# A change to a kernel

A Trainium2 kernel in raw Bass. Each change is traced through the code before it is run; then its result is given, and at the end why.

## The inputs

From the reference program:

~~~python
D_MODEL = 1024
BATCH = 1
SEQ = 256
DEPTH = 2
RET_HEADS = 4
RET_HEAD_DIM = D_MODEL // 8
D_RET = RET_HEADS * RET_HEAD_DIM
RET_CHUNK = 128
ROPE_BASE = 10000.0
POOL_WINDOWS = (2, 4, 8, 16)
POOL_GROUPS = 4
POOL_GROUP_DIM = D_MODEL // 8
D_POOL = POOL_GROUPS * POOL_GROUP_DIM
POOL_OUT_GROUP_DIM = D_MODEL // POOL_GROUPS
D_CONV = D_MODEL // 2
CONV_WIDTH = 31
D_FF = 2816
N_BRANCHES = 3
EPS = 1e-6
D_IN = 4 * D_RET + D_POOL + 2 * D_CONV + N_BRANCHES * D_MODEL
kernel_name = "hybrid_retention_pool_conformer_macaron"
_drawn_inputs = setup_inputs
def setup_inputs(seed: int = 0) -> dict:
    key = jax.random.key(seed)
    ks = jax.random.split(key, 24)
    f32 = jnp.float32
    L, D = DEPTH, D_MODEL
    def nrm(k, shape, scale):
        return jax.random.normal(k, shape, f32) * scale
    def gain(k, shape):
        return 1.0 + 0.05 * jax.random.normal(k, shape, f32)
    return {
        "x": jax.random.normal(ks[0], (BATCH, SEQ, D), f32),
        "positions": jnp.broadcast_to(jnp.arange(SEQ, dtype=jnp.int32)[None, :], (BATCH, SEQ)),
        "norm_ffn1": gain(ks[1], (L, D)),
        "w_ffn1_in": nrm(ks[2], (L, D, 2 * D_FF), D ** -0.5),
        "w_ffn1_out": nrm(ks[3], (L, D_FF, D), D_FF ** -0.5),
        "norm_mix": gain(ks[4], (L, D)),
        "w_in": nrm(ks[5], (L, D, D_IN), D ** -0.5),
        "gate_bias": nrm(ks[6], (L, N_BRANCHES * D), 0.02),
        "w_ret_out": nrm(ks[7], (L, D_RET, D), D_RET ** -0.5),
        "w_pool": nrm(ks[8], (L, POOL_GROUPS, POOL_GROUP_DIM, POOL_OUT_GROUP_DIM), POOL_GROUP_DIM ** -0.5),
        "pool_scale": gain(ks[9], (L, D)),
        "conv_w": nrm(ks[10], (L, CONV_WIDTH, D_CONV), CONV_WIDTH ** -0.5),
        "conv_b": nrm(ks[11], (L, D_CONV), 0.02),
        "conv_ln_g": gain(ks[12], (L, D_CONV)),
        "conv_ln_b": nrm(ks[13], (L, D_CONV), 0.02),
        "w_conv_out": nrm(ks[14], (L, D_CONV, D), D_CONV ** -0.5),
        "w_out": nrm(ks[15], (L, D, D), D ** -0.5),
        "norm_ffn2": gain(ks[16], (L, D)),
        "w_ffn2_in": nrm(ks[17], (L, D, 2 * D_FF), D ** -0.5),
        "w_ffn2_out": nrm(ks[18], (L, D_FF, D), D_FF ** -0.5),
        "norm_final": gain(ks[19], (D,)),
    }
def setup_inputs(seed=0):
    import zlib
    import numpy as np
    out = dict(_drawn_inputs(seed))
    spreads = {}
    factors = {'gate_bias': 8.0, 'conv_b': 3.251, 'conv_ln_b': 7.02}
    for name, (base, spread) in spreads.items():
        noise = np.random.default_rng([zlib.crc32(name.encode()), seed]).standard_normal(out[name].shape)
        drawn = base * np.exp(spread * noise) if base else spread * noise
        out[name] = __import__('jax').numpy.asarray(drawn.astype(out[name].dtype))
    for name, factor in factors.items():
        out[name] = (out[name] * factor).astype(out[name].dtype)
    return out
~~~

## The kernel

This version passes the check below. Parts that the changes do not touch are left out, as marked.

~~~python
from contextlib import ExitStack
import concourse.bass as bass
import numpy as np
from concourse import mybir
ALU = mybir.AluOpType
ACT = mybir.ActivationFunctionType
F32 = mybir.dt.float32
F32R = mybir.dt.float32r
BF16 = mybir.dt.bfloat16
I32 = mybir.dt.int32
U8 = mybir.dt.uint8
U16 = mybir.dt.uint16
P = 128
L = 2
D = 1024
S = 256
T = S // P
KT = D // P
F = 2816
FT = F // P
FB = F // 256
# ... lines 22 to 30 left out
OUT_CHUNKS = [list(range(4)), [4, 5]] + [list(range(k, k + 4)) for k in range(6, FT, 4)]
FFN_CHUNKS = FB + len(OUT_CHUNKS)
MIX = FFN_CHUNKS
(M_A, M_B, M_Q, M_K, M_V, M_G, M_P, M_GATE_POOL, _, M_POOL, M_GATE_RET, _, M_RET, M_GATE_CONV, _,
 M_CONV, M_OUT, _) = range(MIX, MIX + 18)
FFN2 = MIX + 18
CHUNKS = FFN2 + FFN_CHUNKS
HALVES = 2 * CHUNKS
# ... lines 39 to 71 left out
TWO_PI_PARTS.append(float(np.float32(_rest)))
ANGLES_READY = 1 + T + 2 + len(TWO_PI_PARTS) + 1
# ... lines 74 to 79 stand in the diff
    with ExitStack() as ctx:
        def sb(name, shape, dt=F32):
            return ctx.enter_context(nc.sbuf_tensor(name, shape, dt))
        def sem(name):
            return ctx.enter_context(nc.semaphore(name))
        x = sb("x", [P, T, D])
        xT_hi = sb("xT_hi", [P, KT, S], F32R)
        xT_lo = sb("xT_lo", [P, KT, S], F32R)
# ... lines 88 to 105 left out
        half_rs = sb("half_rs", [P, T])
# ... lines 107 to 133 left out
        h_planes = nc.alloc_sbuf_tensor_at("h_planes", [P, 2, 2, T, P], U16, offset=end[0])
        end[0] += 2048
# ... lines 136 to 141 stand in the diff
        qk = place("qk", [P, 2, T, NB])
        v = place("v", [P, T, NB])
# ... lines 144 to 169 left out
        x_landed = [[sem(f"x_landed{t}{c}") for c in (0, 1)] for t in range(T)]
# ... lines 171 to 185 left out
        mm_done = sem("mm_done")
        taken = [[sem(f"acc_taken{t}{b}") for b in (0, 1)] for t in range(T)]
# ... lines 188 to 193 stand in the diff
        h_turned = sem("h_turned")
        h_whole = sem("h_whole")
        silu_ready = sem("silu_ready")
# ... lines 197 to 241 left out
        USE_OF_BANK = {}
        TURN = {}
        uses = [[0, 0] for _ in range(T)]
        def gain(l, norm, k):
# ... lines 246 to 251 stand in the diff
            return slice(n * NB, (n + 1) * NB)
        def bank(name):
            return tr[:, TURN[name] % 2, :]
        def size(hf):
            return HALF_SIZE[hf // 2 % CHUNKS]
        def wait_half_used(e, hf):
            l, g, second = hf // HALVES, hf // 2 % CHUNKS, hf % 2
            if g == M_POOL:
                e.wait_ge(mm_done, PRODUCT[l, g, 1, second])
            elif second:
# ... lines 262 to 266 left out
        def wait_acc_taken(e, l, g, t, n=0):
            b, before = USE_OF_BANK[l, g, t, n]
            e.wait_ge(taken[t][b], before + 1)
        def wait_tr_full(e, name):
            e.wait_ge(tr_full, TURN[name] + 1)
        def wait_tr_taken(e, name):
            e.wait_ge(tr_taken[TURN[name] % 2], TURN[name] // 2 + 1)
        block = ctx.enter_context(nc.Block())
        @block.tensor
        def _(pe):
# ... lines 277 to 279 left out
            def wait_acc_free(l, g, t, n, b):
                before = uses[t][b]
                USE_OF_BANK[l, g, t, n] = b, before
                uses[t][b] += 1
                pe.wait_ge(taken[t][b], before)
            def wait_tr_free(name):
                k = len(TURN)
                TURN[name] = k
                pe.wait_ge(tr_taken[k % 2], k // 2)
# ... lines 289 to 296 left out
            def xT(k, t):
                return xT_hi[:, k, tokens(t)], xT_lo[:, k, tokens(t)]
            def in_block(l, g, t, norm=None, mid={}):
                b = IN_BANK[g]
                wait_acc_free(l, g, t, 0, b)
                for k in range(KT):
                    hf = l * HALVES + 2 * g + k // 4
                    if t == 0 and hf < 2 and k < KT - 1:
                        pe.wait_ge(first_lo, k + 1)
                    elif t == 0 and hf == 1:
                        pe.wait_ge(lo_split, 1)
# ... lines 308 to 314 stand in the diff
                        mm.then_inc(front_used, 1)
                    if k == KT - 1:
# ... lines 317 to 322 stand in the diff
                    b = out_bank(n)
                    closed = last or (l, g, t, n) == (L - 1, CHUNKS - 2, 1, 1)
                    if first:
                        wait_acc_free(l, use, t, n, b)
                    for i, k in enumerate(ks):
                        hf = l * HALVES + 2 * g + i // m
                        if t == 0 and n == 0 and i % m == 0:
                            pe.wait_ge(lo_split, hf)
                        mm = product(acc[:, t, b, :], lhs(k, t),
                                     weights(hf, i % m * D + n * NB, NB),
                                     first and i == 0, closed and i == len(ks) - 1)
                        if t == 1 and n == 1 and i == m - 1:
                            mm.then_inc(front_used, 1)
                        if i == len(ks) - 1 and (last or t == n == 1):
                            done(mm, (l, g, t, n if last else 0))
                        if (n, i) in mid:
                            mid[n, i]()
            def transpose4(name, sources):
                wait_tr_free(name)
# ... lines 342 to 355 stand in the diff
                transpose4(("m", l, t, c), [merged[:, t, c, i * P:(i + 1) * P] for i in range(4)])
            def turn_u(l, t):
                pe.wait_ge(u_ready, l * T + t + 1)
                transpose4(("u", l, t), [ua[:, t, c * P:(c + 1) * P] for c in range(CH)])
            def turn_y(l, t):
                pe.wait_ge(conv_step, (l + 1) * CH * TAPS)
                transpose4(("y", l, t), [y[:, c, tokens(t)] for c in range(CH)])
# ... lines 363 to 367 left out
            def hT(k, t):
# ... lines 369 to 394 stand in the diff
                    hf = l * HALVES + 2 * g + i // m
                    mm = product(acc[:, 1, out_bank(0), :], hT(k, 1), weights(hf, i % m * D, NB),
                                 False, i == len(ks) - 1)
                done(mm, (l, g, 1, 0))
                for part in (0, 1):
                    for i, k in enumerate(ks):
                        hf = l * HALVES + 2 * g + i // m
                        mm = product(ret[:, part, 0:256], hT(k, 1),
                                     weights(hf, i % m * D + NB + part * 256, 256),
                                     i == 0, i == len(ks) - 1)
                    done(mm, (l, g, 1, 1 + part))
# ... lines 406 to 441 left out
            def pool_product(l):
                for t in range(T):
                    for n in (0, 1):
                        b = out_bank(n)
                        hf = l * HALVES + 2 * M_POOL + n
# ... lines 447 to 450 left out
                        for grp in (2 * n, 2 * n + 1):
                            c = (grp - 2 * n) * 256
                            mm = product(acc[:, t, b, c:c + 256], side(grp, t),
# ... lines 454 to 464 stand in the diff
                in_block(l, M_K, 1)
                in_block(l, M_V, 0)
                in_block(l, M_V, 1)
                in_block(l, M_G, 0)
                in_block(l, M_G, 1)
                in_block(l, M_P, 0)
                in_block(l, M_P, 1, mid={3: lambda: scores(l, 0), 5: lambda: scores(l, 1)})
                in_block(l, M_GATE_POOL, 0, mid={3: lambda: inner(l, 0), 4: lambda: inner(l, 1),
# ... lines 473 to 486 left out
                in_block(l, M_GATE_CONV, 0)
                in_block(l, M_GATE_CONV, 1, mid={5: lambda: turn_y(l, 0), 7: lambda: turn_y(l, 1)})
                in_block(l, M_GATE_CONV + 1, 0)
                in_block(l, M_GATE_CONV + 1, 1, mid={2: lambda: turn_yn(l, 0),
                                                     3: lambda: turn_yn(l, 1)})
                pe.wait_ge(conv_lo_ready, l * 2 + 1)
                wide(l, M_CONV, M_CONV, 0, side, range(4), True, True,
                     {(0, 1): lambda: pe.wait_ge(conv_lo_ready, l * 2 + 2)})
                wide(l, M_CONV, M_CONV, 1, side, range(4), True, True,
                     {(0, 1): lambda: turn_merged(l, 0, 0), (1, 1): lambda: turn_merged(l, 0, 1)})
# ... lines 497 to 509 stand in the diff
                    nc.tensor.matmul(ret[:, 0, :], warm[:, 0:P], warm[:, 0:NB], start=True, stop=True)
# ... lines 511 to 519 stand in the diff
                mixer(l)
                ffn(l, 1, (l + 1, 0) if l + 1 < L else None)
        @block.sync
        def _(sp):
            def x_part(t, c):
                return x_in.rearrange("a (t p) d -> p (a t) d", p=P)[:, t, columns(c)]
            def turn_h(l, f, b):
                at = (2 * l + f) * FB + b
                sp.wait_ge(h_split, T * (at + 1))
                sp.wait_ge(h_whole, at)
# ... lines 530 to 535 stand in the diff
                if at >= T:
                    sp.wait_ge(qk_whole, at - T + 1)
                sp.dma_start_transpose(qkT_planes[:, t].rearrange("p a h n -> p (a h) n"),
                                       qk_planes[:, t].rearrange("p a h n -> p (a h n)")
                                       ).then_inc(qk_turned[t], 16)
            def turn_ret(l, t):
                sp.wait_ge(ret_split, l * T + t + 1)
                sp.dma_start_transpose(retT_planes[:, t].rearrange("p a h n -> p (a h) n"),
# ... lines 544 to 547 left out
            sp.dma_start(x[:, 0, columns(0)], x_part(0, 0)).then_inc(x_landed[0][0], 16)
            for i in range(4):
                sp.dma_start(raw[:, 0, columns(i)], half_in(0)[:, columns(i)]
                             ).then_inc(first_landed[i], 16)
            for i in (0, 1):
                s = slice(i * D, (i + 1) * D)
                sp.dma_start(raw[:, 1, s], half_in(1)[:, s]).then_inc(first_landed[4 + i], 16)
            for c in (0, 1):
                sp.dma_start(x[:, 1, columns(c)], x_part(1, c)).then_inc(x_landed[1][c], 16)
            for hf in range(2, ALL_HALVES):
                if hf >= RAWS:
                    wait_half_used(sp, hf - RAWS)
# ... lines 560 to 565 stand in the diff
                        turn_h(l, f, g - f * FFN2)
                for t in range(T):
                    if hf % HALVES == 2 * M_K + RAWS:
                        turn_qk(l, 0, t)
                    if hf % HALVES == 2 * M_V + RAWS:
                        turn_qk(l, 1, t)
                    if hf % HALVES == 2 * M_POOL + 1 + RAWS:
                        turn_ret(l, t)
            for t in range(T):
                sp.wait_ge(out_ready[1], t + 1)
                sp.dma_start(out.rearrange("a (t p) d -> p (a t) d", p=P)[:, t, columns(1)],
                             weighted[:, t, columns(1)]).then_inc(stored, 16)
            sp.wait_ge(stored, 16 * 2 * T)
        @block.scalar
        def _(act):
# ... lines 581 to 583 left out
            act.dma_start(x[:, 0, columns(1)], x_part(0, 1)).then_inc(x_landed[0][1], 16)
            nc.scalar.preload_act_table_set("silu_and_others")
            def cast(hf):
                if hf >= ALL_HALVES:
                    return
                n = size(hf)
                act.wait_ge(raw_landed[hf % RAWS], 16 * (hf // RAWS + (hf % RAWS > 1)))
                if hf // 2 % CHUNKS == M_POOL:
                    act.wait_ge(pool_scaled, 2 * (hf // HALVES) + hf % 2 + 1)
                if hf >= HIGHS:
                    wait_half_used(act, hf - HIGHS)
                nc.scalar.copy(w_hi[:, hf % HIGHS, 0:n], raw[:, hf % RAWS, 0:n]
                               ).then_inc(hi_split, 1)
            def cast_first(i):
                hf, s = i // 4, columns(i % 4)
                if i < 4:
                    act.wait_ge(first_landed[i], 16)
                elif i % 2 == 0:
# ... lines 602 to 623 stand in the diff
                nc.scalar.activation(squares[:], x[:, t, :], ACT.Square, scale=D ** -0.5,
                                     accum_out=meansq[:, t:t + 1]).then_inc(meansq_ready, 1)
            def split_h(l, f, b, t):
                at = (2 * l + f) * FB + b
                wait_acc_taken(act, l, f * FFN2 + b, t)
                act.wait_ge(h_turned, 16 * at)
                nc.scalar.copy(h_planes[:, :, :, t, :],
                               h[:, t, :].bitcast(U16).rearrange("p (k n a) -> p a k n", k=2, a=2)
                               ).then_inc(h_split, 1)
            def h_high(l, f, b):
                act.wait_ge(h_whole, (2 * l + f) * FB + b + 1)
                nc.scalar.copy(hT_hi[:, 2 * b:2 * b + 2, :], hT_whole[:]).then_inc(hT_hi_ready, 1)
            def silu(l, f, b, t):
                g = f * FFN2 + b
                if b == 0:
                    act.wait_ge(rs_ready, l * 6 + 4 * f + t + 1)
                else:
                    wait_acc_taken(act, l, g - 1, t)
# ... lines 642 to 679 stand in the diff
                    if i == 0:
                        split_h(l, f, FB - 1, 0)
# ... lines 682 to 692 stand in the diff
                nc.scalar.activation(dst, acc[:, t, b, :], func,
                                     scale=rs[:, t:t + 1] if scale is None else scale
                                     ).then_inc(taken[t][b], 1)
            def u_high(l, t):
                name = ("u", l, t)
                wait_tr_full(act, name)
                act.wait_ge(pad_zero, l + 1)
                nc.scalar.activation(uT[:, :, PAD + t * P:PAD + (t + 1) * P],
                                     bank(name).rearrange("p (c n) -> p c n", c=CH),
                                     ACT.Copy, scale=0.5).then_inc(tr_taken[TURN[name] % 2], 1)
# ... lines 703 to 731 left out
            def gate_tanh(l, br, n, t):
                wait_acc_taken(act, l, M_GATE[br] + n, t)
                z = gates[:, t, columns(n)]
                nc.scalar.activation(z, z, ACT.Tanh, scale=0.5).then_inc(gate_ready, 1)
# ... lines 736 to 747 left out
            def ln_apply(l, t):
                name = ("y", l, t)
                act.wait_ge(ln_shift_ready, l + 1)
                nc.scalar.activation(pin[:, t, :], bank(name), ACT.Identity,
                                     bias=ln_shift[:, t:t + 1], scale=ln_rstd[:, t:t + 1]
                                     ).then_inc(tr_taken[TURN[name] % 2], 1)
            def conv_silu(l, i):
# ... lines 755 to 762 left out
                a.then_inc(tr_taken[TURN[name] % 2], 1)
            def conv_high(l, i):
                wait_tr_taken(act, ("yn", l, i))
                nc.scalar.copy(sideT_hi[:, 2 * i:2 * i + 2, :],
                               ysilu[:, i, :].rearrange("p (k n) -> p k n", k=2)
                               ).then_inc(side_hi_ready, 1)
            def merged_high(l, t, c):
                name = ("m", l, t, c)
                wait_tr_full(act, name)
                nc.scalar.activation(xT_hi[:, 4 * c:4 * c + 4, tokens(t)],
                                     bank(name).rearrange("p (k n) -> p k n", k=4),
                                     ACT.Copy, scale=0.5).then_inc(x_hi_ready, 1)
# ... lines 775 to 789 stand in the diff
                u_high(l, 1)
                cast(ahead(M_Q) + 1)
                cast(ahead(M_K))
                split_qk(l, 0, 0)
                cast(ahead(M_K) + 1)
                split_qk(l, 0, 1)
                cast(ahead(M_V))
                take(l, M_V, 0, v[:, 0, :])
                split_qk(l, 1, 0)
                cast(ahead(M_V) + 1)
# ... lines 800 to 853 left out
                cast(ahead(M_GATE_CONV + 1) + 1)
                gate_tanh(l, CONV, 1, 0)
                gate_tanh(l, CONV, 1, 1)
                cast(ahead(M_CONV))
                merged_high(l, 0, 0)
                cast(ahead(M_CONV) + 1)
                merged_high(l, 0, 1)
# ... lines 861 to 868 stand in the diff
            cast_first(0)
            cast_first(1)
            x_high(0, 0, 0, 1)
# ... lines 872 to 886 left out
            def store(t):
# ... lines 888 to 892 left out
                act.dma_start(out.rearrange("a (t p) d -> p (a t) d", p=P)[:, t, columns(0)],
                              weighted[:, t, columns(0)]).then_inc(stored, 16)
            for n in (0, 1):
                wait_acc_taken(act, L - 1, FFN2 + FB, 0, n)
                last_square(0, columns(n), n)
            store(0)
            wait_acc_taken(act, L - 1, FFN2 + FB, 1, 0)
# ... lines 900 to 905 left out
        def _(dve):
# ... lines 907 to 910 left out
            def sub(hf):
                if hf >= ALL_HALVES:
                    return
                n = size(hf)
                dve.wait_ge(hi_split, hf)
                nc.vector.tensor_tensor(w_lo[:, hf % RAWS, 0:n], raw[:, hf % RAWS, 0:n],
                                        w_hi[:, hf % HIGHS, 0:n].bitcast(F32),
                                        ALU.subtract).then_inc(lo_split, 1)
# ... lines 919 to 926 left out
            def add_x(l, g, use, t, n, half):
                wait_product(dve, l, g, t, n)
                xs = x[:, t, columns(n)]
# ... lines 930 to 932 left out
            def add_next(l, norm, t, n):
                if l == 0 and norm == 0:
                    return
                if norm == 0:
                    add_x(l - 1, CHUNKS - 1, FFN2 + FB, t, n, True)
                elif norm == 1:
# ... lines 939 to 955 stand in the diff
                dve.wait_ge(hT_hi_ready, at)
                dve.wait_ge(hT_lo_ready, at)
                nc.vector.tensor_copy(
                    hT_whole[:].rearrange("p k n -> p (k n)").bitcast(U16)
                    .rearrange("p (m a) -> p a m", a=2), hT_planes[:]).then_inc(h_whole, 1)
            def h_low(l, f, b):
                dve.wait_ge(hT_hi_ready, (2 * l + f) * FB + b + 1)
                nc.vector.tensor_tensor(hT_lo[:, 2 * b:2 * b + 2, :], hT_whole[:],
                                        hT_hi[:, 2 * b:2 * b + 2, :].bitcast(F32),
                                        ALU.subtract).then_inc(hT_lo_ready, 1)
            def hidden(l, f, b, t):
# ... lines 967 to 1009 stand in the diff
                        h_merge(l, f, FB - 2 + i)
                    sub(hf - 1)
                    sub(hf)
                    if i < 2:
                        h_low(l, f, FB - 2 + i)
                    if i == 2 and l == 0 and f == 0:
                        angles()
# ... lines 1017 to 1023 stand in the diff
                setup[0] += 1
# ... lines 1025 to 1044 left out
            def gated_u(l, t):
                wait_acc_taken(dve, l, M_A, t)
                wait_acc_taken(dve, l, M_B, t)
                nc.vector.scalar_tensor_tensor(ua[:, t, :], ub[:, t, :], 1.0, ua[:, t, :],
                                               ALU.add, ALU.mult).then_inc(u_ready, 1)
            def rotary(l, i, t):
# ... lines 1051 to 1053 left out
                before = l * 2 * T + i * T + t
                wait_product(dve, l, g, t)
                if before:
                    dve.wait_ge(rot_ready, before)
# ... lines 1058 to 1070 left out
                dve.wait_ge(rot_step, 2 * before + 2)
# ... lines 1072 to 1110 left out
            def side_low(l, name, s, k, at):
                dve.wait_ge(side_hi_ready, l * 6 + at)
                nc.vector.tensor_tensor(sideT_lo[s], bank(name).rearrange("p (k n) -> p k n", k=k),
                                        sideT_hi[s].bitcast(F32), ALU.subtract
                                        ).then_inc(tr_taken[TURN[name] % 2], 1)
# ... lines 1116 to 1121 left out
            def decayed(l, hd):
# ... lines 1123 to 1132 left out
                nc.vector.tensor_tensor(st[:, hd % 2, S:S + P], bank(name)[:, S:S + P],
                                        decay[:, hd, 0:P], ALU.mult
                                        ).then_inc(tr_taken[TURN[name] % 2], 1)
# ... lines 1136 to 1165 left out
            def merged_low(l, t, c):
# ... lines 1167 to 1173 left out
                ).then_inc(tr_taken[TURN[name] % 2], 1)
            def ln_stat(l, t):
                name = ("y", l, t)
                wait_tr_full(dve, name)
                nc.vector.bn_stats(ln_stats[:, t, :], bank(name)).then_inc(ln_stats_ready, 1)
# ... lines 1179 to 1197 left out
            def mixer(l):
                def subs(g):
# ... lines 1200 to 1212 stand in the diff
                rotary(l, 0, 0)
                conv_taps(l, 4)
                rotary(l, 0, 1)
                subs(M_K)
# ... lines 1217 to 1219 left out
                subs(M_V)
                conv_taps(l, 15)
                subs(M_G)
# ... lines 1223 to 1277 left out
                subs(M_GATE_CONV + 1)
                gate_z(l, CONV, 1, 0)
                for i in (0, 1):
                    conv_low(l, i)
                gate_z(l, CONV, 1, 1)
# ... lines 1283 to 1297 stand in the diff
            sub_first(1)
            x_low(0, 0, 0, 1)
# ... lines 1300 to 1319 left out
            for n in (0, 1):
                add_next(L, 0, 0, n)
                wait_acc_taken(dve, L - 1, FFN2 + FB, 0, n)
# ... lines 1323 to 1326 left out
            wait_acc_taken(dve, L - 1, FFN2 + FB, 1, 0)
# ... lines 1328 to 1337 left out
        def _(pool):
            pool.wait_ge(constants_set, 4)
            def norm_factor(l, norm):
                for t in range(T):
                    at = l * 6 + 2 * NORM_AT[norm] + t + 1
                    pool.wait_ge(meansq_ready, at)
                    nc.gpsimd.tensor_tensor(meansq_eps[:, t:t + 1], meansq[:, t:t + 1],
                                            small[:, 1:2], ALU.add).then_inc(eps_added, 1)
                    pool.wait_ge(eps_added, at)
                    nc.gpsimd.tensor_tensor(rs[:, t:t + 1], meansq_eps[:, t:t + 1],
                                            small[:, 0:1], ALU.pow).then_inc(pow_done, 1)
                    pool.wait_ge(pow_done, at)
# ... lines 1350 to 1444 left out
    for g0, n in ((0, "1"), (FFN2, "2")):
# ... lines 1446 to 1449 left out
        for i, ks in enumerate(OUT_CHUNKS):
# ... lines 1451 to 1487 left out
~~~

## The check

Each version is built for the chip and then run in the instruction-level simulator with its race detector on. The run must end, and the outputs must be finite and agree with the reference within bounds. A version can fail by a data race, a semaphore race, a deadlock, NaN or inf, wrong values, a read of memory that it has not written, or a refusal by the build. The simulator fills memory that was never written with NaN and refuses most reads of bytes that still belong to an earlier tile.

## Change 1, to the kernel above

~~~diff
--- before.py
+++ after.py
@@ -74,6 +74,7 @@
 ROUND = 1.5 * 2.0 ** 23
 PI_BELOW = 3.1415925
 NORM_AT = {0: 0, 1: 1, 3: 2}
+SEAM = {key: i for i, key in enumerate([(0, 1), (0, 3), (1, 0), (1, 1), (1, 3)])}
 ADDS_BEFORE = {0: CHUNKS - 1, 1: MIX - 1, 3: FFN2 - 1}
 def trunk(nc, x_in, positions, weights_in, gate_bias, pool_scale, norm_final, params, ident_in,
           inv_freq_in, decay_in, band_in, out):
@@ -136,6 +137,9 @@
         hT_planes = nc.alloc_sbuf_tensor_at("hT_planes", [P, 2, 2 * T * P], U16, offset=end[0])
         end[0] += 2048
         hT_whole = place("hT_whole", [P, 2, S])
+        x_planes = h_planes[:].rearrange("p a k t n -> p a (k t) n")
+        xT_planes = hT_planes
+        x_whole = hT_whole[:].rearrange("p k n -> p (k n)").rearrange("p (k n) -> p k n", n=P)
         ffn_end, end[0] = end[0], arena_at
         ua = place("ua", [P, T, NB])
         ub = place("ub", [P, T, NB])
@@ -188,6 +192,10 @@
         tr_full = sem("tr_full")
         tr_taken = [sem(f"tr_taken{b}") for b in (0, 1)]
         x_hi_ready = sem("x_hi_ready")
+        x_lo_ready = sem("x_lo_ready")
+        x_split = sem("x_split")
+        x_turned = sem("x_turned")
+        x_joined = sem("x_joined")
         hT_hi_ready = sem("hT_hi_ready")
         hT_lo_ready = sem("hT_lo_ready")
         h_split = sem("h_split")
@@ -246,6 +254,8 @@
             if l == 0 and norm == 0:
                 return ident_gain[:, P + k:P + k + 1]
             return par[:, l, PAR_GAIN[norm] + k:PAR_GAIN[norm] + k + 1]
+        def piece(l, norm, t, c):
+            return 4 * SEAM[l, norm] + 2 * t + c
         def tokens(t):
             return slice(t * P, (t + 1) * P)
         def columns(n):
@@ -308,7 +318,10 @@
                     elif t == 0 and k % 4 == 0:
                         pe.wait_ge(lo_split, hf)
                     if norm is not None and k % 4 == 0:
-                        wait_tr_taken(pe, ("x", l, norm, t, k // 4))
+                        if (l, norm) in SEAM:
+                            pe.wait_ge(x_lo_ready, piece(l, norm, t, k // 4) + 1)
+                        else:
+                            wait_tr_taken(pe, ("x", l, norm, t, k // 4))
                     mm = product(acc[:, t, b, :], xT(k, t), weights(hf, k % 4 * NB, NB),
                                  k == 0, k == KT - 1)
                     if t == 1 and k == 3:
@@ -317,6 +330,11 @@
                         done(mm, (l, g, t, 0))
                     if k in mid:
                         mid[k]()
+            def two_blocks(l, g, norm, mid={}):
+                in_block(l, g, 0, norm)
+                in_block(l, g + 1, 0)
+                in_block(l, g, 1, norm, mid)
+                in_block(l, g + 1, 1)
             def wide(l, g, use, t, lhs, ks, first, last, mid={}):
                 m = len(ks) // 2
                 for n in (0, 1):
@@ -342,14 +360,9 @@
                 for i, s in enumerate(sources):
                     mm = nc.tensor.transpose(bank(name)[:, i * P:(i + 1) * P], s, ident)
                 mm.then_inc(tr_full, 1)
-            def turn_x(l, norm, t, c):
-                if l == 0 and norm == 0:
-                    pe.wait_ge(x_landed[t][c], 16)
-                elif norm == 0:
-                    wait_acc_taken(pe, l - 1, FFN2 + FB, t, c)
-                else:
-                    wait_acc_taken(pe, l, FB if norm == 1 else M_OUT, t, c)
-                transpose4(("x", l, norm, t, c),
+            def turn_first_x(t, c):
+                pe.wait_ge(x_landed[t][c], 16)
+                transpose4(("x", 0, 0, t, c),
                            [x[:, t, (4 * c + i) * P:(4 * c + i + 1) * P] for i in range(4)])
             def turn_merged(l, t, c):
                 pe.wait_ge(merged_all, l * 4 + 2 * t + c + 1)
@@ -369,26 +382,37 @@
                 return hT_hi[:, k, tokens(t)], hT_lo[:, k, tokens(t)]
             def ffn(l, f, after):
                 g0, norm = f * FFN2, 3 * f
-                in_block(l, g0, 0, norm, {3: lambda: turn_x(l, norm, 1, 0),
-                                          5: lambda: turn_x(l, norm, 1, 1)} if l + f == 0 else
-                         {1: lambda: turn_x(l, norm, 1, 0), 4: lambda: turn_x(l, norm, 1, 1)})
-                in_block(l, g0, 1, norm)
-                for b in range(1, FB):
+                if l + f == 0:
+                    in_block(l, g0, 0, norm, {3: lambda: turn_first_x(1, 0),
+                                              5: lambda: turn_first_x(1, 1)})
+                    in_block(l, g0, 1, norm)
+                    in_block(l, g0 + 1, 0)
+                    in_block(l, g0 + 1, 1)
+                else:
+                    two_blocks(l, g0, norm)
+                for b in range(2, FB):
                     in_block(l, g0 + b, 0)
                     in_block(l, g0 + b, 1)
                 final = len(OUT_CHUNKS) - 1
-                for i, ks in enumerate(OUT_CHUNKS):
-                    g = g0 + FB + i
-                    pe.wait_ge(hT_lo_ready, (2 * l + f) * FB + ks[-1] // 2 + 1)
-                    mid = {}
-                    if i == final and after:
-                        mid = {(0, 0): lambda: turn_x(*after, 0, 0),
-                               (0, 2): lambda: turn_x(*after, 0, 1)}
-                    wide(l, g, g0 + FB, 0, hT, ks, i == 0, i == final)
-                    if i == final and not after:
-                        last_products(l, g, ks)
+                def step(i, t):
+                    ks = OUT_CHUNKS[i]
+                    if t == 0:
+                        pe.wait_ge(hT_lo_ready, (2 * l + f) * FB + ks[-1] // 2 + 1)
+                    if i == final and t == 1 and not after:
+                        last_products(l, g0 + FB + i, ks)
                     else:
-                        wide(l, g, g0 + FB, 1, hT, ks, i == 0, i == final, mid)
+                        wide(l, g0 + FB + i, g0 + FB, t, hT, ks, i == 0, i == final)
+                for i in range(final - 1):
+                    step(i, 0)
+                    step(i, 1)
+                if after:
+                    for t in range(T):
+                        step(final - 1, t)
+                        step(final, t)
+                else:
+                    for i in (final - 1, final):
+                        step(i, 0)
+                        step(i, 1)
             def last_products(l, g, ks):
                 m = len(ks) // 2
                 for i, k in enumerate(ks):
@@ -454,11 +478,7 @@
                                          weights(hf, c, 256), True, True)
                         done(mm, (l, M_POOL, t, n))
             def mixer(l):
-                in_block(l, M_A, 0, 1, {1: lambda: turn_x(l, 1, 1, 0),
-                                        4: lambda: turn_x(l, 1, 1, 1)})
-                in_block(l, M_A, 1, 1)
-                in_block(l, M_B, 0)
-                in_block(l, M_B, 1, mid={3: lambda: turn_u(l, 0)})
+                two_blocks(l, M_A, 1, {5: lambda: turn_u(l, 0)})
                 in_block(l, M_Q, 0, mid={3: lambda: turn_u(l, 1)})
                 in_block(l, M_Q, 1)
                 in_block(l, M_K, 0)
@@ -497,13 +517,12 @@
                 wait_tr_taken(pe, ("m", l, 0, 0))
                 wide(l, M_OUT, M_OUT, 0, xT, range(4), True, False,
                      {(0, 2): lambda: turn_merged(l, 1, 0), (1, 1): lambda: turn_merged(l, 1, 1)})
+                wait_tr_taken(pe, ("m", l, 0, 1))
+                wide(l, M_OUT + 1, M_OUT, 0, xT, range(4, 8), False, True)
                 wait_tr_taken(pe, ("m", l, 1, 0))
                 wide(l, M_OUT, M_OUT, 1, xT, range(4), True, False)
-                wait_tr_taken(pe, ("m", l, 0, 1))
-                wide(l, M_OUT + 1, M_OUT, 0, xT, range(4, 8), False, True)
                 wait_tr_taken(pe, ("m", l, 1, 1))
-                wide(l, M_OUT + 1, M_OUT, 1, xT, range(4, 8), False, True,
-                     {(0, 0): lambda: turn_x(l, 3, 0, 0), (0, 2): lambda: turn_x(l, 3, 0, 1)})
+                wide(l, M_OUT + 1, M_OUT, 1, xT, range(4, 8), False, True)
             def keep_busy(n):
                 warm = scale_row[:].bitcast(BF16)
                 for _ in range(n):
@@ -511,9 +530,9 @@
             pe.wait_ge(warm_set, 1)
             keep_busy(6)
             pe.wait_ge(ident_landed, 16)
-            turn_x(0, 0, 0, 0)
+            turn_first_x(0, 0)
             keep_busy(2)
-            turn_x(0, 0, 0, 1)
+            turn_first_x(0, 1)
             keep_busy(6)
             for l in range(L):
                 ffn(l, 0, (l, 1))
@@ -530,6 +549,13 @@
                 sp.dma_start_transpose(hT_planes[:].rearrange("p a (g n) -> p (a g) n", n=P),
                                        h_planes[:].rearrange("p a k t n -> p (a k t n)")
                                        ).then_inc(h_turned, 16)
+            def turn_x(l, norm, t, c):
+                at = piece(l, norm, t, c)
+                sp.wait_ge(x_split, at + 1)
+                sp.wait_ge(x_joined, at)
+                sp.dma_start_transpose(xT_planes[:].rearrange("p a (g n) -> p (a g) n", n=P),
+                                       x_planes.rearrange("p a k n -> p (a k n)")
+                                       ).then_inc(x_turned, 16)
             def turn_qk(l, i, t):
                 at = 2 * T * l + T * i + t
                 sp.wait_ge(qk_split, at + 1)
@@ -560,6 +586,11 @@
                 n = size(hf)
                 sp.dma_start(raw[:, hf % RAWS, 0:n], half_in(hf)[:, 0:n]
                              ).then_inc(raw_landed[hf % RAWS], 16)
+                for at, norm in ((0, 0), (MIX, 1), (FFN2, 3)):
+                    if (hf // HALVES, norm) in SEAM:
+                        for ahead, t, c in ((2, 0, 0), (2, 0, 1), (5, 1, 0), (6, 1, 1)):
+                            if hf % HALVES == 2 * at + ahead:
+                                turn_x(hf // HALVES, norm, t, c)
                 l, g = hf // HALVES, (hf % HALVES - RAWS - 1) // 2
                 for f in (0, 1):
                     if hf % 2 == 0 and f * FFN2 <= g < f * FFN2 + FB:
@@ -602,22 +633,34 @@
                     act.wait_ge(first_landed[2 + i // 2], 16)
                 nc.scalar.copy(w_hi[:, hf, s], raw[:, hf, s]
                                ).then_inc(first_hi if i < 7 else hi_split, 1)
+            def wait_x(l, norm, t, c):
+                if l == 0 and norm == 0:
+                    act.wait_ge(x_landed[t][c], 16)
+                elif norm == 0:
+                    wait_acc_taken(act, l - 1, FFN2 + FB, t, c)
+                else:
+                    wait_acc_taken(act, l, FB if norm == 1 else M_OUT, t, c)
+            def split_x(l, norm, t, c):
+                wait_x(l, norm, t, c)
+                act.wait_ge(x_turned, 16 * piece(l, norm, t, c))
+                nc.scalar.copy(x_planes,
+                               x[:, t, columns(c)].bitcast(U16)
+                               .rearrange("p (k n a) -> p a k n", k=4, a=2)).then_inc(x_split, 1)
             def x_high(l, norm, t, c):
-                wait_tr_full(act, ("x", l, norm, t, c))
+                if (l, norm) in SEAM:
+                    act.wait_ge(x_joined, piece(l, norm, t, c) + 1)
+                else:
+                    wait_tr_full(act, ("x", l, norm, t, c))
                 for i in range(4):
                     k = 4 * c + i
-                    nc.scalar.activation(xT_hi[:, k, tokens(t)],
-                                         bank(("x", l, norm, t, c))[:, i * P:(i + 1) * P],
+                    src = (x_whole[:, i, :] if (l, norm) in SEAM else
+                           bank(("x", l, norm, t, c))[:, i * P:(i + 1) * P])
+                    nc.scalar.activation(xT_hi[:, k, tokens(t)], src,
                                          ACT.Copy, scale=gain(l, norm, k)
                                          ).then_inc(x_hi_ready, 1)
             def square(l, norm, t):
                 for c in (0, 1):
-                    if l == 0 and norm == 0:
-                        act.wait_ge(x_landed[t][c], 16)
-                    elif norm == 0:
-                        wait_acc_taken(act, l - 1, FFN2 + FB, t, c)
-                    else:
-                        wait_acc_taken(act, l, FB if norm == 1 else M_OUT, t, c)
+                    wait_x(l, norm, t, c)
                 at = l * 6 + 2 * NORM_AT[norm] + t
                 if at:
                     act.wait_ge(meansq_ready, at)
@@ -642,38 +685,62 @@
                 wait_product(act, l, g, t)
                 nc.scalar.activation(silu_gate[:, t, :], acc[:, t, IN_BANK[g], 0:256],
                                      ACT.Silu, scale=rs[:, t:t + 1]).then_inc(silu_ready, 1)
-            def begin(l, norm, g):
+            def begin_first():
+                x_high(0, 0, 1, 0)
+                x_high(0, 0, 1, 1)
+                square(0, 0, 0)
+                for hf in (2, 3, 4):
+                    cast(hf)
+                square(0, 0, 1)
+            def seam(l, norm, hf):
+                split_x(l, norm, 0, 0)
+                square(l, norm, 0)
+                split_x(l, norm, 0, 1)
+                x_high(l, norm, 0, 0)
+                cast(hf + 1)
+                cast(hf + 2)
+                x_high(l, norm, 0, 1)
+                split_x(l, norm, 1, 0)
+                cast(hf + 3)
+                split_x(l, norm, 1, 1)
                 x_high(l, norm, 1, 0)
+                cast(hf + 4)
+                square(l, norm, 1)
                 x_high(l, norm, 1, 1)
-                if l == 0 and norm == 0:
-                    square(l, norm, 0)
-                    for hf in (2, 3):
-                        cast(hf)
-                cast(l * HALVES + 2 * g + 4)
-                square(l, norm, 1)
-            def finish(l, norm, hf):
-                cast(hf)
-                x_high(l, norm, 0, 0)
-                x_high(l, norm, 0, 1)
-                square(l, norm, 0)
-                cast(hf + 1)
             def ffn(l, f, after):
                 g0 = f * FFN2
-                for b in range(FB):
-                    hf = l * HALVES + 2 * (g0 + b) + 4
-                    if b == 0:
-                        begin(l, 3 * f, g0)
-                    else:
-                        silu(l, f, b - 1, 1)
-                        cast(hf)
-                        split_h(l, f, b - 1, 0)
-                        split_h(l, f, b - 1, 1)
+                def ahead(b):
+                    return l * HALVES + 2 * (g0 + b) + 4
+                if l + f == 0:
+                    begin_first()
+                    silu(l, f, 0, 0)
+                    cast(ahead(0) + 1)
+                    silu(l, f, 0, 1)
+                    cast(ahead(1))
+                    split_h(l, f, 0, 0)
+                    split_h(l, f, 0, 1)
+                    silu(l, f, 1, 0)
+                    cast(ahead(1) + 1)
+                else:
+                    silu(l, f, 0, 0)
+                    split_h(l, f, 0, 0)
+                    silu(l, f, 1, 0)
+                    cast(ahead(0) + 1)
+                    silu(l, f, 0, 1)
+                    cast(ahead(1))
+                    split_h(l, f, 0, 1)
+                    cast(ahead(1) + 1)
+                for b in range(2, FB):
+                    silu(l, f, b - 1, 1)
+                    cast(ahead(b))
+                    split_h(l, f, b - 1, 0)
+                    split_h(l, f, b - 1, 1)
                     silu(l, f, b, 0)
-                    if b > 1:
-                        h_high(l, f, b - 2)
-                    cast(hf + 1)
-                for i in range(len(OUT_CHUNKS) - 1):
-                    hf = l * HALVES + 2 * (g0 + FB + i) + 4
+                    h_high(l, f, b - 2)
+                    cast(ahead(b) + 1)
+                final = len(OUT_CHUNKS) - 1
+                for i in range(final):
+                    hf = ahead(FB + i)
                     if i == 0:
                         silu(l, f, FB - 1, 1)
                     cast(hf)
@@ -682,11 +749,12 @@
                         split_h(l, f, FB - 1, 1)
                     if i < 2:
                         h_high(l, f, FB - 2 + i)
-                    cast(hf + 1)
+                    if i < final - 1:
+                        cast(hf + 1)
                 if after:
                     if l == f == 0:
                         act.wait_ge(par_landed, 16)
-                    finish(*after, l * HALVES + 2 * (g0 + FFN_CHUNKS - 1) + 4)
+                    seam(*after, ahead(FFN_CHUNKS - 2))
             def take(l, g, t, dst, func=ACT.Copy, scale=None):
                 wait_product(act, l, g, t)
                 b = IN_BANK[g]
@@ -775,15 +843,14 @@
             def mixer(l):
                 def ahead(g):
                     return l * HALVES + 2 * g + 4
-                begin(l, 1, M_A)
                 act.wait_ge(rs_ready, l * 6 + 2 + 1)
                 take(l, M_A, 0, ua[:, 0, :])
+                take(l, M_B, 0, ub[:, 0, :], ACT.Tanh, half_rs[:, 0:1])
                 cast(ahead(M_A) + 1)
+                u_high(l, 0)
                 act.wait_ge(rs_ready, l * 6 + 2 + 2)
                 take(l, M_A, 1, ua[:, 1, :])
                 cast(ahead(M_B))
-                take(l, M_B, 0, ub[:, 0, :], ACT.Tanh, half_rs[:, 0:1])
-                u_high(l, 0)
                 cast(ahead(M_B) + 1)
                 take(l, M_B, 1, ub[:, 1, :], ACT.Tanh, half_rs[:, 1:2])
                 cast(ahead(M_Q))
@@ -861,8 +928,7 @@
                 merged_high(l, 1, 0)
                 cast(ahead(M_OUT))
                 merged_high(l, 1, 1)
-                cast(ahead(M_OUT) + 1)
-                finish(l, 3, ahead(M_OUT + 1))
+                seam(l, 3, ahead(M_OUT))
             act.wait_ge(ident_landed, 16)
             x_high(0, 0, 0, 0)
             act.dma_start(par[:], params.rearrange("l p n -> p l n")).then_inc(par_landed, 16)
@@ -939,17 +1005,25 @@
                     add_x(l, MIX - 1, FB, t, n, True)
                 else:
                     add_x(l, FFN2 - 1, M_OUT, t, n, False)
+            def x_join(l, norm, t, c):
+                dve.wait_ge(x_turned, 16 * (piece(l, norm, t, c) + 1))
+                dve.wait_ge(x_lo_ready, piece(l, norm, t, c))
+                nc.vector.tensor_copy(hT_whole[:].rearrange("p k n -> p (k n)").bitcast(U16)
+                                      .rearrange("p (m a) -> p a m", a=2), xT_planes[:]
+                                      ).then_inc(x_joined, 1)
             def x_low(l, norm, t, c):
-                name = ("x", l, norm, t, c)
                 x_high_count[0] += 4
                 dve.wait_ge(x_hi_ready, x_high_count[0])
                 for i in range(4):
                     k = 4 * c + i
+                    src = (x_whole[:, i, :] if (l, norm) in SEAM else
+                           bank(("x", l, norm, t, c))[:, i * P:(i + 1) * P])
                     a = nc.vector.scalar_tensor_tensor(
-                        xT_lo[:, k, tokens(t)], bank(name)[:, i * P:(i + 1) * P],
+                        xT_lo[:, k, tokens(t)], src,
                         gain(l, norm, k), xT_hi[:, k, tokens(t)].bitcast(F32),
                         ALU.mult, ALU.subtract)
-                a.then_inc(tr_taken[TURN[name] % 2], 1)
+                a.then_inc(x_lo_ready if (l, norm) in SEAM else
+                           tr_taken[TURN["x", l, norm, t, c] % 2], 1)
             def h_merge(l, f, b):
                 at = (2 * l + f) * FB + b
                 dve.wait_ge(h_turned, 16 * (at + 1))
@@ -967,43 +1041,58 @@
                 g = f * FFN2 + b
                 if b:
                     dve.wait_ge(h_split, T * ((2 * l + f) * FB + b - 1) + t + 1)
-                dve.wait_ge(silu_ready, 2 * FB * (2 * l + f) + 2 * b + t + 1)
+                before = 2 * t + b if b < 2 and l + f else 2 * b + t
+                dve.wait_ge(silu_ready, 2 * FB * (2 * l + f) + before + 1)
                 nc.vector.scalar_tensor_tensor(h[:, t, :], acc[:, t, IN_BANK[g], 256:512],
                                                rs[:, t:t + 1], silu_gate[:, t, :],
                                                ALU.mult, ALU.mult
                                                ).then_inc(taken[t][IN_BANK[g]], 1)
-            def begin(l, norm, hf=None):
-                add_next(l, norm, 1, 1)
-                if hf is not None:
-                    sub(hf)
-                x_low(l, norm, 1, 0)
-                x_low(l, norm, 1, 1)
-            def finish(l, norm, hf):
-                sub(hf)
+            def seam(l, norm, hf):
                 add_next(l, norm, 0, 0)
                 add_next(l, norm, 0, 1)
+                x_join(l, norm, 0, 0)
                 x_low(l, norm, 0, 0)
+                x_join(l, norm, 0, 1)
+                sub(hf + 1)
                 add_next(l, norm, 1, 0)
                 x_low(l, norm, 0, 1)
+                add_next(l, norm, 1, 1)
+                sub(hf + 2)
+                x_join(l, norm, 1, 0)
+                sub(hf + 3)
+                x_low(l, norm, 1, 0)
+                x_join(l, norm, 1, 1)
+                sub(hf + 4)
+                x_low(l, norm, 1, 1)
             def ffn(l, f, after):
                 g0 = f * FFN2
-                for b in range(FB):
-                    hf = l * HALVES + 2 * (g0 + b) + 4
-                    if b == 0:
-                        begin(l, 3 * f, hf - 2 if l + f else None)
-                        if l == f == 0:
-                            sub(2)
-                    else:
-                        hidden(l, f, b - 1, 1)
-                    if b > 1:
-                        h_merge(l, f, b - 2)
-                    sub(hf - 1)
-                    sub(hf)
+                def ahead(b):
+                    return l * HALVES + 2 * (g0 + b) + 4
+                if l + f == 0:
+                    x_low(0, 0, 1, 0)
+                    x_low(0, 0, 1, 1)
+                    for hf in (2, 3, 4):
+                        sub(hf)
+                    hidden(l, f, 0, 0)
+                    hidden(l, f, 0, 1)
+                    sub(ahead(1) - 1)
+                    sub(ahead(1))
+                    hidden(l, f, 1, 0)
+                else:
+                    hidden(l, f, 0, 0)
+                    hidden(l, f, 1, 0)
+                    sub(ahead(1) - 1)
+                    hidden(l, f, 0, 1)
+                    sub(ahead(1))
+                for b in range(2, FB):
+                    hidden(l, f, b - 1, 1)
+                    h_merge(l, f, b - 2)
+                    sub(ahead(b) - 1)
+                    sub(ahead(b))
                     hidden(l, f, b, 0)
-                    if b > 1:
-                        h_low(l, f, b - 2)
+                    h_low(l, f, b - 2)
                 for i in range(len(OUT_CHUNKS) - 1):
-                    hf = l * HALVES + 2 * (g0 + FB + i) + 4
+                    hf = ahead(FB + i)
                     if i == 0:
                         hidden(l, f, FB - 1, 1)
                     if i < 2:
@@ -1017,7 +1106,7 @@
                 if after:
                     if l == f == 0:
                         dve.wait_ge(par_landed, 16)
-                    finish(*after, l * HALVES + 2 * (g0 + FFN_CHUNKS - 1) + 3)
+                    seam(*after, ahead(FFN_CHUNKS - 2))
             setup = [0]
             def link(instruction):
                 instruction.then_inc(setup_dve, 1)
@@ -1200,13 +1289,11 @@
                     sub(l * HALVES + 2 * g + 3)
                     sub(l * HALVES + 2 * g + 4)
                 taps_done[0] = 0
-                begin(l, 1, l * HALVES + 2 * M_A + 2)
                 nc.vector.memset(uT[:, :, 0:PAD], 0.0).then_inc(pad_zero, 1)
-                subs(M_A)
                 if l == 0:
                     sines()
+                gated_u(l, 0)
                 subs(M_B)
-                gated_u(l, 0)
                 gated_u(l, 1)
                 subs(M_Q)
                 dve.wait_ge(pad_zero, l + 1)
@@ -1283,15 +1370,16 @@
                 sub(l * HALVES + 2 * M_CONV + 3)
                 merge(l, CONV, 0, 0, merged_all)
                 merge(l, CONV, 0, 1, merged_all)
+                sub(l * HALVES + 2 * M_CONV + 4)
                 merged_low(l, 0, 0)
                 merge(l, CONV, 1, 0, merged_all)
                 merged_low(l, 0, 1)
                 merge(l, CONV, 1, 1, merged_all)
+                sub(l * HALVES + 2 * M_OUT + 3)
                 merged_low(l, 1, 0)
-                sub(l * HALVES + 2 * M_CONV + 4)
                 merged_low(l, 1, 1)
-                subs(M_OUT)
-                finish(l, 3, l * HALVES + 2 * (M_OUT + 1) + 3)
+                sub(l * HALVES + 2 * M_OUT + 4)
+                seam(l, 3, l * HALVES + 2 * M_OUT + 4)
             dve.wait_ge(ident_landed, 16)
             x_low(0, 0, 0, 0)
             sub_first(0)
~~~

### Trace

**Step 1, the hunks in order.**
- `SEAM` numbers five norms 0..4; `piece` gives 0..19.
- `x_planes`, `xT_planes`, `x_whole` alias `h_planes`, `hT_planes`, `hT_whole`.
- New semaphores: `x_lo_ready`, `x_split`, `x_turned`, `x_joined`.
- PE: `in_block` waits `x_lo_ready` at a seam. `two_blocks` runs g/t0, g+1/t0, g/t1, g+1/t1. `turn_x` leaves PE except for the first norm. The last two out chunks and M_OUT run t0 first.
- SP: `turn_x` DMA transposes at halves +2, +2, +5, +6.
- ACT: `split_x`, `seam`, reordered casts and silu.
- DVE: `x_join`, `x_low` from SBUF, `seam`, reordered `hidden` and subs.
- Mixer: M_A/M_B takes, `u_high`, `gated_u`, casts and subs move.

**Step 2, shapes of the new turn.** `split_x` takes 512 fp32 of `x`, viewed as 1024 U16 `(k n a)` with k=4, a=2, into `[P,2,4,128]`; `h_planes` `[P,2,2,T,P]` has the same 1024. The transpose emits eight 128x128 blocks, in order (a g), into `hT_planes` `[P,2,512]`. `x_join` interleaves a innermost, so word g*128+n of `hT_whole` (512 fp32) is rebuilt, and `x_whole[:, i, :]` is block i. The dtype is 2-byte and the DMA is issued from SP, as the Trainium skill's DMA page requires. ACT and DVE move U16 values below 2^24, exact in fp32. Bits survive.

**Step 3, piece handshake.** Piece 0: `split_x` waits `x_turned` 0; SP waits `x_split` 1, `x_joined` 0; the join waits `x_turned` 16, `x_lo_ready` 0; `x_high` waits `x_joined` 1; `x_low` raises `x_lo_ready` to 1. Piece 1: its split waits 16, SP waits `x_joined` 1, the join waits `x_lo_ready` 1. Piece 19 waits 304, 19 and 19 likewise. Only one transpose counts on `x_turned` at a time, because SP's `x_joined` wait follows the previous landing. No intermediate count of 16 can be mistaken.

**Step 4, could aliased FFN buffers still be busy?** At the start of a seam the last h transpose was awaited by `h_merge`, whose `h_whole` ACT awaited in `h_high`; `split_x` follows on ACT. `hT_planes` was read by that same `h_merge`, and SP's `x_split` wait comes after it. `hT_whole` was read by `h_high`, awaited by `h_low` through `hT_hi_ready`. At the end, ACT's `x_high(1,1)` awaited the last `x_joined`, so `split_h` and `turn_h` come after every plane read. `x_low` waits `x_hi_ready`, so ACT's reads precede the DVE `h_merge`. These chains hold.

**Step 5, arena against the mixer.** `ua` and `ub` take the arena's first 8192 bytes; ACT may write them while the DVE's last `x_low` reads `x_whole`. Is there overlap? The offset of `hT_whole` depends on lines 107-133, left out; it is the last FFN object placed, after `h_planes` and `hT_planes`, 2 KiB each. The printed lines show no overlap. Plane reads are over by then through `x_joined`.

**Step 6, xT overwritten early?** At norm 3, `x_high(0,0)` follows `square(l,3,0)`, which waits both columns of t0. The new order finishes M_OUT and M_OUT+1 for t0 first, so PE has ended its t0 reads. `split_x(1,1)` precedes `x_high(1,0)`, which covers t1.

**Step 7, accumulator order.** The interleaved groups are for different t, hence `acc[:, t, b]` differ; start and stop flags stay with the first and last chunk of each group. `front_used` still rises chunk by chunk: final-1/t1 precedes final/t1, M_OUT/t1 precedes M_OUT+1/t1, g/t1 precedes g+1/t1. `lo_split` waits at t0 come before the t1 users.

**Step 8, cast and sub counts.** OUT_CHUNKS has 6 entries, so final=5, FFN_CHUNKS=17, and `ahead(15)` is 2·at where at = g0+17. The out loop reaches cast 2·at; the seam adds +1..+4; the mixer resumes with `ahead(M_A)+1` = +5. DVE seam subs are +1..+4, then `subs(M_B)` is +5, +6. A later FFN casts +5, +6, +7, then `ahead(2)` = +8; subs +5, +6, then +7, +8. M_OUT: subs 2·M_OUT+2, +3, +4, then the seam from +5. The first FFN keeps 2,3,4, then 5,6,7. With no `after`, the omitted cast is at ALL_HALVES, a no-op. None skipped or doubled.

**Step 9, silu and hidden.** The new ACT order is (0,0), (1,0), (0,1), (1,1) as (b,t); `2 * t + b` gives 0,1,2,3. `hidden(1,0)` needs one `h_split`, from `split_h(0,0)`, issued before `silu(1,0)`. Correct.

**Step 10, can the seam lock up?** ACT's `cast(hf + 4)` waits half 2·at+4-HIGHS and SP's `turn_x(1,1)` follows a load waiting half 2·at+6-RAWS. HIGHS and RAWS are left out. `front_used` for half 2·at comes at t=1, k=3, which needs only piece (1,0). So HIGHS=4 with RAWS=6 works: load +5 waits 2·at-1, load +6 waits 2·at, and piece (1,1) is needed only at k=4. RAWS=5 would make turn (1,0) wait for a matmul needing it. The lookahead of 4 in `ahead` suits HIGHS=4; for RAWS no printed line decides.

**Step 11, the rest of the seam's waits under those values.** DVE `sub(hf+1)` needs cast +1, after `x_high(0,0)`, which needs only the first join. Cast +2 needs half 2·at-2, from PE's final/t1, free of x. g+1/t0 needs subs +2 and +3, both issued before `x_low(1,0)`, whose `x_high` follows cast +3. A cycle does not form.

**Step 12, mixer stall.** `turn_u(l,0)` sits at k=5 of M_A/t1. It needs `gated_u(l,0)`, hence takes of M_A/t0 and M_B/t0, which ACT issues before cast +5. ACT's seam needs M_A/t1 at most up to k=3. Likewise M_OUT/t1 needs `merged_low(1,0)`, whose `merged_high` precedes `cast(ahead(M_OUT))`, and sub 2·M_OUT+3, cast earlier. Both advance.

**Step 13, `half_rs[:, 0:1]`.** `take(M_B, 0)` now runs after the t0 `rs_ready` only. The Pool loop goes by t and waits `pow_done` inside it; the line writing `half_rs` is left out.

**Step 14, weighing.** The riskiest new access is `split_x` into planes that h used and that h uses again; ACT's `h_whole` wait before and `x_joined` wait after close it. No printed line fails. The residual risk is a deadlock from the unseen RAWS, then `half_rs` or arena placement. The offsets +5 and +6 fit a consistent ring, so a pass is forecast.

Verdict before the run: it passes the check (chance of passing: 75 in 100).

### Result

The version passed the check. It also gave the right result on a Trainium2 chip.

## Why change 1 passed

A near version failed with a data race:

~~~text
RaceCondition: Single-core race (core 0)
WRITE(hT_whole_58) without proper synchronization with prior op READ(hT_whole_58) which is DVE instruction #120, but this WRITE is only synchronized with DVE instructions through #119.
Prior Instruction I-8351 : DVE TensorScalarPtr wait:S[x_hi_ready]>=20 out=[dt.float32r@xT_lo_set:[[2048, 128], [1, 128]]] in=[dt.float32@hT_whole_58_set:[[512, 128], [1, 128]], dt.float32@par_set+8:[[320, 128], [1, 1]], dt.float32@xT_hi_set:[[2048, 128], [1, 128]]] op0=AluOpType.mult reverse0=False op1=AluOpType.subtract reverse1=False apply_transpose=False is_tensor_scalar_addr=False is_scalar_tensor_tensor=True is_tensor_tensor_scan=False negate_second_output=False 
[cut]
~~~

From that version to this one:

~~~diff
--- before.py
+++ after.py
@@ -1008,4 +1008,5 @@
             def x_join(l, norm, t, c):
                 dve.wait_ge(x_turned, 16 * (piece(l, norm, t, c) + 1))
+                dve.wait_ge(x_lo_ready, piece(l, norm, t, c))
                 nc.vector.tensor_copy(hT_whole[:].rearrange("p k n -> p (k n)").bitcast(U16)
                                       .rearrange("p (m a) -> p a m", a=2), xT_planes[:]
~~~

The riskiest point is `hT_whole`, one buffer refilled for every piece. On the DVE queue `seam` issues `x_low(l, norm, 0, 0)`, which reads `x_whole`, and directly after it `x_join(l, norm, 0, 1)`, which overwrites the same bytes. Queue order alone did not satisfy the checker, even on one engine.

The near version lacked only `dve.wait_ge(x_lo_ready, piece(l, norm, t, c))`. Its message names the first read of piece 0. `x_hi_ready>=20` is 16 from the four first-norm pieces plus 4, and the output `xT_lo` and the inputs `hT_whole` and `xT_hi` start at offset 0. The unsynchronized write to `hT_whole` is likely the `tensor_copy` of piece 1's join. Its remaining wait, `x_turned` 32, runs back through SP's `x_joined` wait to piece 0's join, likely #119. That join precedes read #120, so nothing covers the read.

Here the last of the four reads does `a.then_inc(x_lo_ready ...)`, and join n waits for n, so the earlier piece's reads are finished. That this same-engine write after a read needs synchronization comes from the message. The Trainium skill measures only same-engine read-after-write on the Vector engine. The given result includes a correct chip run of this version; no chip run of the near version is shown.

The trace in hindsight. The forecast was right, but the trace never named the hazard the near version shows. Step 3 counted the deciding wait ("the join waits `x_lo_ready` 1") purely as a handshake. Step 4 followed ACT's reads of `hT_whole` and left out DVE's own `x_low` reads, and step 14 put the main risk in the `split_x` planes.

Step 8 is false in "the omitted cast is at ALL_HALVES": in the last FFN `ahead(15)` is already 4·CHUNKS, so the omitted half is 4·CHUNKS + 1. That is one past ALL_HALVES if, as likely, it equals `L * HALVES`; still a no-op.

Steps 5, 10 and 13 rested on left-out lines, and step 10 guessed HIGHS and RAWS. The pass settles that arena placement, ring sizes and `half_rs` caused no failure in the check.

To carry over. When a change reuses one SBUF buffer piece by piece on a single Vector queue, check that each refill comes after a wait or an explicit drain that covers the last read of the previous piece, including that queue's own reads.
